# A change to a kernel

A Trainium2 kernel in raw Bass. Each change is traced through the code before it is run; then its result is given, and at the end why.

## The inputs

From the reference program:

~~~python
D_MODEL = 1024
BATCH = 1
SEQ = 512
DEPTH = 2
DEC_BATCH = 1
DEC_SEQ = 64
PAST_LEN = 256
CHUNK = 64
N_MIXERS = 2
N_LAYERS_A = (DEPTH + 1) // 2
N_LAYERS_B = DEPTH // 2
HEAD_DIM = 64
N_HEADS_A = 16
N_KV_A = 4
GQA_REP = N_HEADS_A // N_KV_A
N_IDX_HEADS = 8
IDX_DIM = 64
IDX_ROPE_DIM = 32
TOPK_CAP = 256
N_HEADS_B = 16
D_FF = -(-8 * D_MODEL // (3 * 256)) * 256
ROPE_THETA = 10000.0
QBLOCK = 128
EPS = 1e-6
FORGET_BIAS_MEAN = 3.0
A_WIDTHS = (N_HEADS_A * HEAD_DIM, N_KV_A * HEAD_DIM, N_KV_A * HEAD_DIM, N_IDX_HEADS * IDX_DIM, IDX_DIM, N_IDX_HEADS)
A_IN = sum(A_WIDTHS)
B_INNER = N_HEADS_B * HEAD_DIM
B_WIDTHS = (B_INNER, B_INNER, B_INNER, B_INNER, N_HEADS_B)
B_IN = sum(B_WIDTHS)
kernel_name = "dsa_fox_streaming_encoder_step"
_drawn_inputs = setup_inputs
def setup_inputs(seed: int = 0) -> dict:
    key = jax.random.key(seed)
    ks = jax.random.split(key, 24)
    def nrm(k, shape, s):
        return jax.random.normal(k, shape, jnp.float32) * s
    d = D_MODEL
    return {
        "x_prompt": nrm(ks[0], (BATCH, SEQ, d), 1.0),
        "x_sample": nrm(ks[1], (DEC_BATCH, DEC_SEQ, d), 1.0),
        "cache_a_k": nrm(ks[2], (N_LAYERS_A, DEC_BATCH, PAST_LEN, N_KV_A, HEAD_DIM), 1.0),
        "cache_a_v": nrm(ks[3], (N_LAYERS_A, DEC_BATCH, PAST_LEN, N_KV_A, HEAD_DIM), 1.0),
        "cache_a_kidx": nrm(ks[4], (N_LAYERS_A, DEC_BATCH, PAST_LEN, IDX_DIM), 1.0),
        "cache_b_k": nrm(ks[5], (N_LAYERS_B, DEC_BATCH, PAST_LEN, N_HEADS_B, HEAD_DIM), 1.0),
        "cache_b_v": nrm(ks[6], (N_LAYERS_B, DEC_BATCH, PAST_LEN, N_HEADS_B, HEAD_DIM), 1.0),
        "cache_b_logf": jax.nn.log_sigmoid(FORGET_BIAS_MEAN + nrm(ks[7], (N_LAYERS_B, DEC_BATCH, PAST_LEN, N_HEADS_B), 1.0)),
        "c_prompt": nrm(ks[8], (BATCH, d), 1.0),
        "c_sample": nrm(ks[9], (DEC_BATCH, d), 1.0),
        "w_ada": nrm(ks[10], (DEPTH, d, 6 * d), 0.5 * d ** -0.5),
        "b_ada": nrm(ks[11], (DEPTH, 6 * d), 0.01),
        "g_mix": 1.0 + nrm(ks[12], (DEPTH, d), 0.02),
        "g_ffn": 1.0 + nrm(ks[13], (DEPTH, d), 0.02),
        "w_in_a": nrm(ks[14], (N_LAYERS_A, d, A_IN), d ** -0.5),
        "w_out_a": nrm(ks[15], (N_LAYERS_A, N_HEADS_A * HEAD_DIM, d), (N_HEADS_A * HEAD_DIM) ** -0.5),
        "w_in_b": nrm(ks[16], (N_LAYERS_B, d, B_IN), d ** -0.5),
        "b_forget": FORGET_BIAS_MEAN + nrm(ks[17], (N_LAYERS_B, N_HEADS_B), 0.1),
        "w_out_b": nrm(ks[18], (N_LAYERS_B, B_INNER, d), B_INNER ** -0.5),
        "w_ffn_in": nrm(ks[19], (DEPTH, d, 2 * D_FF), d ** -0.5),
        "w_ffn_out": nrm(ks[20], (DEPTH, D_FF, d), D_FF ** -0.5),
        "w_ada_final": nrm(ks[21], (d, 2 * d), 0.5 * d ** -0.5),
        "b_ada_final": nrm(ks[22], (2 * d,), 0.01),
        "g_final": 1.0 + nrm(ks[23], (d,), 0.02),
    }
def setup_inputs(seed=0):
    import zlib
    import numpy as np
    out = dict(_drawn_inputs(seed))
    spreads = {}
    factors = {'cache_b_k': 4.822,
     'cache_b_v': 3.725,
     'cache_b_logf': 8.0,
     'b_ada': 3.345,
     'g_mix': 2.806,
     'g_ffn': 7.159,
     'b_ada_final': 4.275,
     'g_final': 3.028}
    for name, (base, spread) in spreads.items():
        noise = np.random.default_rng([zlib.crc32(name.encode()), seed]).standard_normal(out[name].shape)
        drawn = base * np.exp(spread * noise) if base else spread * noise
        out[name] = __import__('jax').numpy.asarray(drawn.astype(out[name].dtype))
    for name, factor in factors.items():
        out[name] = (out[name] * factor).astype(out[name].dtype)
    return out
~~~

## The kernel

This version passes the check below. Parts that the changes do not touch are left out, as marked.

~~~python
from contextlib import ExitStack
import numpy as np
import concourse.bass as bass
from concourse import mybir
from concourse.alu_op_type import AluOpType as ALU
F32 = mybir.dt.float32
F32R = mybir.dt.float32r
BF16 = mybir.dt.bfloat16
ACT = mybir.ActivationFunctionType
ds = bass.ds
P = 128
D = 1024
# ... lines 13 to 18 left out
KT = D // P
# ... lines 20 to 42 left out
U_FG = U_F0 + 2 * FFN_N
U_B = U_FG + 1
U_OB = U_B + 4 * PAIRS
# ... lines 46 to 52 left out
T_LF = T_A + 9 * PAIRS // 2
T_B0 = T_LF + 1
T_LFO = T_B0 + 2
T_B = T_B0 + 5
ACT_N0, ACT_N1, ACT_N2, ACT_OB, ACT_N3 = (KT * i for i in range(5))
def rope_of(u):
    return u if u < U_V else u - 2
def host_constants():
    pos = np.concatenate([np.arange(NP_), PAST + np.arange(NS)]).astype(np.float32)
    ident = np.eye(P, dtype=np.float32)
    tri = np.where(np.arange(P)[None, :] <= np.arange(P)[:, None], 0.0, NEG).astype(np.float32)
    out = [ident, tri]
    tables = []
    for half in (32, 16):
        perm = np.zeros((P, P), np.float32)
        cos = np.ones((P, TOK), np.float32)
        sin = np.zeros((P, TOK), np.float32)
        inv = (np.float32(THETA) ** (-np.arange(half, dtype=np.float32) / np.float32(half))).astype(np.float32)
        ang = (pos[:, None] * inv[None, :]).astype(np.float32)
        for h in range(2):
            for d in range(2 * half):
                row = 64 * h + d
                first = d < half
                perm[row + half if first else row - half, row] = 1.0
                cos[row] = np.cos(ang[:, d % half])
                sin[row] = np.sin(ang[:, d % half]) * (-1.0 if first else 1.0)
        out.append(perm)
        tables += [cos, sin]
    return np.concatenate(out + tables, axis=1).astype(np.float32)
NCONST = 4 * P
def encoder_step(nc, i, o):
    ctx = ExitStack()
    with ctx:
        def sem(name):
            return ctx.enter_context(nc.semaphore(name))
        def sb(name, shape, dt=F32, scope=ctx):
            return scope.enter_context(nc.sbuf_tensor(name, shape, dt))
        x = sb("x", [P, KT, TOK])
# ... lines 91 to 96 stand in the diff
        consts = sb("consts", [P, NCONST])
        ident, tri = consts[:, 0:P], consts[:, P:2 * P]
        perm_q, perm_i = consts[:, 2 * P:3 * P], consts[:, 3 * P:4 * P]
        ident_b = sb("ident_b", [P, P], BF16)
        tri_b = sb("tri_b", [P, P], BF16)
        ones = sb("ones", [P, P])
        vecs = sb("vecs", [P, P])
        gains = sb("gains", [P, 40])
        cs_w = sb("cs_w", [P, KT, 32])
        ada_row = sb("ada_row", [P, 512])
        mods = sb("mods", [P, 112, 2])
        mulA = sb("mulA", [P, 5, KT, 2])
        bias_f = sb("bias_f", [16, 1])
        negmax = sb("negmax", [P, 4, 3])
        rowsum = sb("rowsum", [P, 4, 3])
        rinv = sb("rinv", [P, 4, 3])
        top8 = sb("top8", [P, 4, 8])
        eps = sb("eps", [P, 1])
        cell = sb("cell", [P, 9])
        s = ExitStack()
        rows1 = sb("rows1", [P, P], scope=s)
        rows2 = sb("rows2", [40, P], scope=s)
        x_in = sb("x_in", [P, 5, D], scope=s)
        s.close()
        s = ExitStack()
        fo = sb("fo", [P, KT, TOK], scope=s)
        y_tok = sb("y_tok", [P, 10, 512], scope=s)
        sb("norm_pad", [P, 2 * HT * TOK + 2 * TOK - KT * TOK - 10 * 512], scope=s)
        sq = sb("sq", [P, 2, TOK], scope=s)
        ssq = sb("ssq", [P, TOK], scope=s)
        root = sb("root", [P, 6], scope=s)
        rstd = sb("rstd", [P, 5], scope=s)
        s.close()
        s = ExitStack()
        hid_hi = sb("hid_hi", [P, HT, TOK], F32R, scope=s)
        hid_lo = sb("hid_lo", [P, HT, TOK], F32R, scope=s)
        sg = sb("sg", [P, TOK], scope=s)
        hf = sb("hf", [P, TOK], scope=s)
# ... lines 135 to 148 left out
        b = ExitStack()
        kc_in = sb("kc_in", [P, 2, NG, 2, HD], scope=b)
        kic_in = sb("kic_in", [P, 2, 2, HD], scope=b)
        b.close()
        sb("kout_pad", [P, 5 * NG * HD + 5 * HD], scope=a)
        b = ExitStack()
        sb("ada0_pad", [P, 2048], scope=b)
        ada0_tail = sb("ada0_tail", [P, 3, 2048], scope=b)
        b.close()
        b = ExitStack()
        tables = sb("tables", [P, 4, TOK], scope=b)
        rawb = sb("rawb", [P, 2, TOK], scope=b)
        permb = sb("permb", [P, 2, TOK], scope=b)
        vTb = sb("vTb", [P, TOK], scope=b)
        kR = sb("kR", [P, TOK], scope=b)
        qiT = sb("qiT", [P, 4, TOK], scope=b)
        rel = sb("rel", [P, 2, 512], scope=b)
        wi_t = sb("wi_t", [P, 5, NIDX], scope=b)
        b.close()
        b = ExitStack()
        qS_a = sb("qS_a", [P, 2, TOK], scope=b)
        kS_a = sb("kS_a", [P, NK], scope=b)
        vS_a = sb("vS_a", [P, 7, HD], scope=b)
        pr_a = sb("pr_a", [P, PR[4]], scope=b)
        ps_a = sb("ps_a", [P, PAST + NS], scope=b)
        pT_a = sb("pT_a", [P, 2, 512], scope=b)
        pTs_a = sb("pTs_a", [P, 3, P], scope=b)
        ada_raw2 = sb("ada_raw2", [P, 2048], scope=b)
        b.close()
        a.close()
        b = ExitStack()
        fw = ExitStack()
        zb = sb("zb", [16, TOK], scope=fw)
        eb = sb("eb", [16, TOK], scope=fw)
        ub = sb("ub", [16, TOK], scope=fw)
        rb = sb("rb", [16, TOK], scope=fw)
        lb = sb("lb", [16, TOK], scope=fw)
        lfs = sb("lfs", [16, PAST + NS], scope=fw)
# ... lines 187 to 193 stand in the diff
        pT_b = sb("pT_b", [P, 2, 512], scope=b)
        pTs_b = sb("pTs_b", [P, 3, P], scope=b)
        sb("forget_pad", [P, 64 + TOK], scope=b)
        qS_b = sb("qS_b", [P, 2, TOK], scope=b)
        kS_b = sb("kS_b", [P, 2, NK], scope=b)
        vS_b = sb("vS_b", [P, 2, 7, P], scope=b)
        vTb_b = sb("vTb_b", [P, TOK], scope=b)
        kout_b = sb("kout_b", [P, 5, P], scope=b)
# ... lines 202 to 207 stand in the diff
        T = ctx.enter_context(nc.psum_tensor("T", [P, 512], F32))
        O = ctx.enter_context(nc.psum_tensor("O", [P, 512], F32))
        y_bank = [T[:, :], O[:, :], lin[:, 0, 0, :], lin[:, 0, 1, :], lin[:, 1, 0, :], lin[:, 1, 1, :]]
        S2, T2, adaO = lin[:, 0, :, :], lin[:, 1, 0, :], lin[:, 1, 1, :]
        cum_dram = nc.dram_tensor("cum_dram", [16, NK], F32, kind="Internal").ap()
        const_in = sem("const_in")
        rows_in = sem("rows_in")
        x_loaded = [sem(f"x_loaded{t}") for t in range(5)]
        cache_in = sem("cache_in")
        raw_in = [sem("raw_in0"), sem("raw_in1")]
        whi_done, wlo_done = sem("whi_done"), sem("wlo_done")
        mm_done = sem("mm_done")
        lin_free = [sem("lin_free0"), sem("lin_free1")]
        ada0_in = [sem(f"ada0_in{kt}") for kt in range(KT)]
        ada_in = [sem("ada_in0"), sem("ada_in1"), sem("ada_in2")]
        ada_used, ada_row_done = sem("ada_used"), sem("ada_row_done")
        cs_zero, cs_done, ones_done = sem("cs_zero"), sem("cs_done"), sem("ones_done")
        t_ready, t_free = sem("t_ready"), sem("t_free")
        muls_step = sem("muls_step")
        sq_done, ssq_done, ss_done, root_done = sem("sq_done"), sem("ssq_done"), sem("ss_done"), sem("root_done")
        rstd_done, rstd_spread = sem("rstd_done"), sem("rstd_spread")
        y_done, f_done, acthi_done, act_ready = sem("y_done"), sem("f_done"), sem("acthi_done"), sem("act_ready")
        raw_done, perm_done, rope_step, rope_done = sem("raw_done"), sem("perm_done"), sem("rope_step"), sem("rope_done")
        ropev_step = sem("ropev_step")
        kdup_done, kidup_done = sem("kdup_done"), sem("kidup_done")
        idx_done, rel_done, sc_step = sem("idx_done"), sem("rel_done"), sem("sc_step")
        top_step, mask_done = sem("top_step"), sem("mask_done")
        out_sent, kv_sent = sem("out_sent"), sem("kv_sent")
        q_staged, k_staged, v_staged = sem("q_staged"), sem("k_staged"), sem("v_staged")
        t2_ready, t2_free = sem("t2_ready"), sem("t2_free")
        so_ready, so_free, ohi_done, olo_done = sem("so_ready"), sem("so_free"), sem("ohi_done"), sem("olo_done")
        s_done, max_done, exp_done, rinv_done, norm_done = (
            sem("s_done"), sem("max_done"), sem("exp_done"), sem("rinv_done"), sem("norm_done"))
        pv_done, o_free = sem("pv_done"), sem("o_free")
        hidhi_done, hid_ready, silu_done = sem("hidhi_done"), sem("hid_ready"), sem("silu_done")
        z_done, lf_act, lf_dve = sem("z_done"), sem("lf_act"), sem("lf_dve")
        cum_out = sem("cum_out")
        bk_in = [sem("bk_in0"), sem("bk_in1")]
        kvc_in = [sem("kvc_in0"), sem("kvc_in1")]
# ... lines 247 to 260 left out
        def _(sp):
# ... lines 262 to 292 left out
            def w_load(u, src, kt, cols, it=0, per=0):
                if u >= 2:
                    sp.wait_ge(wlo_done, per * it + u - 1)
                sp.dma_start(w_raw[:, u % 2, 0:kt * cols].rearrange("p (t n) -> p t n", t=kt),
                             src.rearrange("(t p) n -> p t n", p=P)).then_inc(raw_in[u % 2], 16)
            wa = i["w_in_a"][0]
            w_load(U_KIW, wa[:, 2048:2120], KT, 72)
            for j in range(4):
                w_load(U_QI + j, wa[:, 1536 + j * P:1536 + (j + 1) * P], KT, P)
# ... lines 302 to 309 left out
            for j in range(2):
                w_load(U_K + j, wa[:, 1024 + j * P:1024 + (j + 1) * P], KT, P)
            for j in range(2):
                w_load(U_V + j, wa[:, 1280 + j * P:1280 + (j + 1) * P], KT, P)
            w_load(U_Q, wa[:, 0:P], KT, P)
            for n in range(KT, KT + 2):
                ada_load(n, ada_src(1, n - KT))
            for j in range(1, 3):
                w_load(U_Q + j, wa[:, j * P:(j + 1) * P], KT, P)
            for j in range(3, PAIRS):
                w_load(U_Q + j, wa[:, j * P:(j + 1) * P], KT, P)
                for n in range(2 * j + 4, 2 * j + 6):
                    ada_load(n, ada_src(n // KT, n % KT))
            def out_loads(u0, w, kt, done=0):
                with sp.Fori(0, KT // 2 - done) as it:
                    for r in range(2):
                        w_load(u0 + 2 * done + r, w[:, ds((2 * it + 2 * done + r) * P, P)], kt, P, it, 2)
            def ffn_half_loads(layer, half, u0):
                wi, wo = i["w_ffn_in"][layer], i["w_ffn_out"][layer]
                t0 = half * HT
                def tile(u, t, it, per):
                    w_load(u, wi[:, ds(t * P, P)], KT, P, it, per)
                    w_load(u + 1, wi[:, ds(t * P + DFF, P)], KT, P, it, per)
                with sp.Fori(0, HT) as it:
                    tile(u0, it + t0, it, 2)
                out_loads(u0 + 2 * HT, wo[half * WCOL:(half + 1) * WCOL, :], HT)
            for m in range(2):
                w_load(U_OA + m, i["w_out_a"][0][:, m * P:(m + 1) * P], KT, P)
                for n in range(2 * (PAIRS + m) + 4, 2 * (PAIRS + m) + 6):
                    ada_load(n, ada_src(n // KT, n % KT))
            def ada_loads(src, it):
                for j in range(KT):
                    sp.wait_ge(ada_used, KT * it + 3 * KT + (j - 2 if j >= 3 else min(j - 1, 0)))
                    sp.dma_start(ada_place(j)[0], src[j * P:(j + 1) * P, :]).then_inc(ada_in[j % 3], 16)
            sp.wait_ge(sc_step, 33)
            with sp.Fori(0, 3) as it:
                ada_loads(i["w_ada"][1, :, ds(2048 * it, 2048)], it)
            ada_loads(i["w_ada_final"], 3)
            out_loads(U_OA, i["w_out_a"][0], KT, 1)
            ffn_half_loads(0, 0, U_F0)
# ... lines 350 to 356 stand in the diff
                if guard:
                    sp.wait_ge(pv_done, 8 * it + guard)
                cols = ds(pair * P, P)
                sp.dma_start(kc_b[:, par, :, :],
                             i["cache_b_k"][0, 0].rearrange("(t p) h d -> p t (h d)", p=P)[:, :, cols])\
                  .then_inc(kvc_in[par], 16)
                sp.dma_start(vS_b[:, par, 4:6, :],
                             i["cache_b_v"][0, 0].rearrange("(t p) h d -> p t (h d)", p=P)[:, :, cols])\
                  .then_inc(kvc_in[par], 16)
            def bias_load(par, pair, it=0, guard=True):
                if guard:
                    sp.wait_ge(max_done, 8 * it + guard)
                for e in range(2):
# ... lines 370 to 377 stand in the diff
            sp.wait_ge(cum_out, 16)
            bias_load(0, 0, guard=False)
            bias_load(1, 1, guard=False)
            kv_cache_load(1, 1, guard=False)
            for c in range(1, 4):
                w_load(U_B + 4 + c, wb[:, c * D + P:c * D + 2 * P], KT, P)
            with sp.Fori(0, PAIRS // 2 - 1) as it:
                for r in range(2):
                    pair = 2 * it + r + 2
                    for c in range(4):
                        w_load(U_B + 8 + 4 * r + c, wb[:, ds(pair * P + c * D, P)], KT, P, it, 8)
                        if c == 1:
                            bias_load(r, pair, it, 4 * (PAIRS + r) + 4)
                            kv_cache_load(r, pair, it, 4 * (PAIRS + r) + 4)
            out_loads(U_OB, i["w_out_b"][0], KT)
            ffn_half_loads(1, 0, U_F1)
            ffn_half_loads(1, 1, U_F1 + FFN_N)
            for j in range(10):
                h, t = j // 5, j % 5
                sp.wait_ge(y_free[j % 2], j // 2 + 1)
                dst = o["y_p"][0, t * P:(t + 1) * P, :] if t < 4 else o["y_s"][0]
                sp.dma_start(dst[:, h * 512:(h + 1) * 512], y_tok[0:P if t < 4 else NS, j, :]).then_inc(y_sent, 16)
            sp.wait_ge(out_sent, 16 * N_OUT_A)
            sp.wait_ge(kv_sent, 16 * 4 * PAIRS)
            sp.wait_ge(y_sent, 16 * 10)
        @block.tensor
        def _(pe):
            def lin_part(u, part, kt, m, hi, lo, it=0, per=0, ready=None, some=None):
                steps = [(p, t) for p in range(3) for t in range(kt)]
                if part is not None:
                    a, b = ((0, 6), (6, 9), (9, 12), (0, 4), (4, 8), (8, 12))[part]
                    steps = steps[a * kt // 4:b * kt // 4]
                if some is not None:
                    steps = some
                if steps[0] == (0, 0):
                    pe.wait_ge(whi_done, per * it + u + 1)
                    if u >= 2:
                        pe.wait_ge(lin_free[u % 2], (per // 2) * it + u // 2)
# ... lines 416 to 773 left out
            linear(U_B + 1)
            linear(U_B + 2)
            k_tokens(0, 0, U_B + 1, T_B0)
            k_tokens(1, 0, U_B + 1, T_B0)
            pe.wait_ge(lf_dve, LF_DONE)
            t_use(T_LFO)
# ... lines 780 to 783 left out
            s_unit(0, 0, 32, 0, 8, qS_b[:, 0, :], kS_b[:, 0, :],
                   [(lin_free[U_B % 2], free_count(U_B)), (t_free, T_B0 + 2)], True)
            linear(U_B + 3)
            v_tokens(0, U_B + 2, T_B0 + 3)
            v_tokens(1, U_B + 2, T_B0 + 3)
# ... lines 789 to 795 left out
            def b_body(it, last_turn):
                for r in range(2):
                    nxt = not (last_turn and r == 1)
                    for k in range(4):
                        n = 32 + 4 * r + k
                        u = U_B + 4 * (r + 1) + k
# ... lines 802 to 807 left out
                        if not (last_turn and r == 1 and k == 3):
                            k2, r2 = (k + 1) % 4, r + (k == 3)
                            ready = []
                            if k2 == 0:
                                ready = b_ready(U_B + 4 * r2, r2 % 2, 1 + r2 // 2, it, 8)
# ... lines 813 to 844 left out
        def _(act):
            A = nc.scalar.activation
            def split_hi(u, n, it=0, per=0):
                act.wait_ge(raw_in[u % 2], 16 * ((per // 2) * it + u // 2 + 1))
                if u >= 2:
                    act.wait_ge(mm_done, per * it + u - 1)
                A(w_hi[:, u % 2, 0:n], w_raw[:, u % 2, 0:n], ACT.Copy).then_inc(whi_done, 1)
# ... lines 852 to 863 left out
            def norm(nz, act_base, between=None):
                A(root[:, 5:6], eps[:, 0:1], ACT.Sqrt)
                act.wait_ge(ss_done, nz + 1)
                A(root[:, 0:5], S[:, 0, 0:5], ACT.Sqrt, scale=1.0 / D, bias=eps[:, 0:1]).then_inc(root_done, 1)
# ... lines 868 to 885 left out
            norm(0, ACT_N0, lambda: (ada_evac(0), split_hi(U_KIW, KT * 72), split_hi(U_QI, N)))
# ... lines 887 to 923 left out
            split_hi(U_QI + 1, N)
            raw_evac(U_QI)
            split_hi(U_QI + 2, N)
# ... lines 927 to 931 left out
            split_hi(U_QI + 3, N)
# ... lines 933 to 941 left out
            act.dma_start(o["kidx_p"][0, 0].rearrange("(t p) d -> p t d", p=P), kiout[:, 0:4, :]).then_inc(out_sent, 16)
            act.dma_start(o["kidx_s"][0, 0], kiout[0:NS, 4, :]).then_inc(out_sent, 16)
            split_hi(U_K, N)
            perm_evac(U_QI + 2)
            raw_evac(U_QI + 3)
            split_hi(U_K + 1, N)
# ... lines 948 to 957 left out
            for j in range(4):
                idx_relu(4 * j)
                split_hi(nxt[j], N)
# ... lines 961 to 978 left out
            for name, buf, row in (("a_k", kout, 4), ("a_v", v4, 6)):
                act.dma_start(o[name + "_p"][0, 0].rearrange("(t p) g d -> p t (g d)", p=P), buf[:, 0:4, :])\
                    .then_inc(out_sent, 16)
                act.dma_start(o[name + "_s"][0, 0].rearrange("p g d -> p (g d)"), buf[0:NS, row, :])\
                    .then_inc(out_sent, 16)
            raw_evac(U_Q)
            for j in range(1, PAIRS):
                if j + 1 < PAIRS:
                    split_hi(U_Q + j + 1, N)
                else:
                    split_hi(U_OA, N)
# ... lines 990 to 995 left out
            def exp_unit(k, n, it, per, pr, ps):
                act.wait_ge(max_done, per * it + n + 1)
                for e in range(2):
                    buf = probs(pr, k, e)
                    last = A(buf, buf, ACT.Exp, scale=-1.0, bias=negmax[:, k, e:e + 1],
                             accum_out=rowsum[:, k, e:e + 1])
                if k == 0:
                    last = A(ps[:, :], ps[:, :], ACT.Exp, scale=-1.0, bias=negmax[:, 0, 2:3],
# ... lines 1004 to 1041 left out
            def o_hi(first, end):
                if first == 0:
                    act.wait_ge(mm_done, U_OB)
                act.wait_ge(o_free, PAIRS + end)
                for kt in range(first, end):
                    A(act_hi[:, kt, :], qo[:, kt, :], ACT.Copy).then_inc(acthi_done, 1)
            def out_stage(u0, n, n_next, nz=None):
                def tile(r, it, per, cols, more=True):
                    if more:
                        split_hi(u0 + r + 1, cols, it, per)
                    if nz is not None:
                        act.wait_ge(lin_free[(u0 + r) % 2], (per // 2) * it + free_count(u0 + r))
                        square(nz, r, it, per)
                with act.Fori(0, KT // 2 - 1) as it:
                    for r in range(2):
                        tile(r, it, 2, n)
                tile(KT - 2, 0, 0, n)
                tile(KT - 1, 0, 0, n_next, bool(n_next))
            def ffn_half(u0, hid_base, n_next, nz=None, ahead=False):
                def tile(j, u, it, per, n2=N, split=True):
                    if split:
                        split_hi(u + 1, N, it, per)
                    act.wait_ge(mm_done, per * it + u + 1)
                    if u != U_F0:
                        act.wait_ge(hid_ready, (per // 2) * it + hid_base + j)
                    A(halves(sg[:, :]), lin[:, u % 2, :, 0:HALF], ACT.Silu).then_inc(lin_free[u % 2], 1)
                    split_hi(u + 2, n2, it, per)
                    act.wait_ge(lin_free[(u + 1) % 2], (per // 2) * it + free_count(u + 1))
                    A(hid_hi[:, ds(it + j, 1), :], hf[:, :].rearrange("p (a c) -> p a c", a=1), ACT.Copy)\
                        .then_inc(hidhi_done, 1)
                tile(0, u0, 0, 0, split=not ahead)
                with act.Fori(0, HT - 2) as it:
                    tile(1, u0 + 2, it, 2)
                tile(HT - 1, u0 + 2 * HT - 2, 0, 0, HT * P)
                out_stage(u0 + 2 * HT, HT * P, n_next, nz)
            act.wait_ge(out_sent, 16 * 6)
            out_stage(U_OA, N, N, 1)
            norm(1, ACT_N1, lambda: split_hi(U_F0 + 1, N))
# ... lines 1080 to 1094 stand in the diff
                A(halves(qS_b[:, par, :]), lin[:, u % 2, :, 0:HALF], ACT.Copy).then_inc(lin_free[u % 2], 1)
            def v_evac_b(u, it=0, per=0):
                act.wait_ge(mm_done, per * it + u + 1)
                A(halves(vTb_b[:, :]), lin[:, u % 2, :, 0:HALF], ACT.Copy).then_inc(lin_free[u % 2], 1)
            def g_evac(par, u, it=0, per=0):
                act.wait_ge(mm_done, per * it + u + 1)
                A(halves(gsig[:, par, :]), lin[:, u % 2, :, 0:HALF], ACT.Exp, scale=-1.0).then_inc(lin_free[u % 2], 1)
            def k_tokens_evac(par, pair, t, sent, it=0, tper=0):
                act.wait_ge(t_ready, tper * it + t + 1)
                if sent is not None:
                    act.wait_ge(kv_sent, sent)
                A(kout_b[:, 0:4, :], T[:, :].rearrange("p (t c) -> p t c", t=4), ACT.Copy).then_inc(t_free, 1)
                act.wait_ge(t_ready, tper * it + t + 2)
                A(kout_b[0:NS, 4, :], T[0:NS, 0:P], ACT.Copy)
                A(kS_b[:, par, NP_:NP_ + PAST], T[:, P:3 * P], ACT.Copy).then_inc(t_free, 1)
                act.wait_ge(t_free, tper * it + t + 2)
                cols = ds(pair * P, P)
                act.dma_start(o["b_k_p"][0, 0].rearrange("(t p) h d -> p t (h d)", p=P)[:, :, cols], kout_b[:, 0:4, :])\
                    .then_inc(kv_sent, 16)
                act.dma_start(o["b_k_s"][0, 0].rearrange("p h d -> p (h d)")[:, cols], kout_b[0:NS, 4, :])\
                    .then_inc(kv_sent, 16)
            def v_tokens_evac(par, pair, t, it=0, tper=0):
                act.wait_ge(t_ready, tper * it + t + 1)
                A(vS_b[:, par, 0:3, :], T[:, 0:3 * P].rearrange("p (t c) -> p t c", t=3), ACT.Copy).then_inc(t_free, 1)
                act.wait_ge(t_ready, tper * it + t + 2)
                A(vS_b[:, par, 3, :], T[:, 0:P], ACT.Copy)
                A(vS_b[0:NS, par, 6, :], T[0:NS, P:2 * P], ACT.Copy).then_inc(t_free, 1)
                act.wait_ge(t_free, tper * it + t + 2)
                cols = ds(pair * P, P)
                act.dma_start(o["b_v_p"][0, 0].rearrange("(t p) h d -> p t (h d)", p=P)[:, :, cols],
                              vS_b[:, par, 0:4, :]).then_inc(kv_sent, 16)
                act.dma_start(o["b_v_s"][0, 0].rearrange("p h d -> p (h d)")[:, cols], vS_b[0:NS, par, 6, :])\
                    .then_inc(kv_sent, 16)
            act.wait_ge(t_ready, T_LF + 1)
            q_evac(0, U_B)
            split_hi(U_B + 2, N)
            act.wait_ge(mm_done, U_B + 2)
            A(kS_b[:, 0, 0:HALF], lin[:, (U_B + 1) % 2, 0, 0:HALF], ACT.Copy)
            A(kS_b[:, 0, HALF:NP_], lin[:, (U_B + 1) % 2, 1, 0:NP_ - HALF], ACT.Copy)
            A(kS_b[:, 0, NP_ + PAST:NK], lin[:, (U_B + 1) % 2, 1, NP_ - HALF:HALF], ACT.Copy)\
                .then_inc(lin_free[(U_B + 1) % 2], 1)
            split_hi(U_B + 3, N)
            v_evac_b(U_B + 2)
            k_tokens_evac(0, 0, T_B0, None)
            split_hi(U_B + 4, N)
            act.wait_ge(t_ready, T_LFO + 1)
            A(lf_tok[:, 0:4, :], T[:, 0:64].rearrange("p (t c) -> p t c", t=4), ACT.Copy)
            A(lf_tok[0:NS, 4, :], T[0:NS, 64:80], ACT.Copy).then_inc(t_free, 1)
            act.wait_ge(t_free, T_LFO + 1)
# ... lines 1144 to 1150 stand in the diff
            def b_body(it, last_turn):
                for r in range(2):
                    nxt = not (last_turn and r == 1)
                    for k in range(4):
                        n = 32 + 4 * r + k
                        u = U_B + 4 * (r + 1) + k
                        t = T_B + 13 * r + (0, 3, 5, 9)[k]
                        if not nxt:
                            t = T_B + 13 * r + (0 if k == 0 else 1 + 2 * k)
                        par2 = (r + 1) % 2
                        pair2 = 2 * it + r + 1
                        if not nxt and k == 0:
                            o_hi(0, 3)
                        pT_evac(k, t, n, it, 8, 26, pT_b)
                        if not nxt and k < 2:
                            o_hi(3 * (k + 1), min(3 * (k + 2), KT - 1))
                        if not (last_turn and r == 1 and k == 3):
                            exp_unit((k + 1) % 4, n + 1, it, 8, pr_b, ps_b)
                        if nxt:
                            split_hi(u + 1, N, it, 8)
                            if k == 0:
                                q_evac(par2, u, it, 8)
                            if k == 2:
                                k_tokens_evac(par2, pair2, T_B + 13 * r + 7, 64 * (2 * it + r + 1), it, 26)
                                v_evac_b(u, it, 8)
                            if k == 3:
                                v_tokens_evac(par2, pair2, T_B + 13 * r + 11, it, 26)
                                g_evac(par2, u, it, 8)
            with act.Fori(0, PAIRS // 2 - 1) as it:
                b_body(it, False)
            b_body(PAIRS // 2 - 1, True)
            o_hi(KT - 1, KT)
            act.wait_ge(kv_sent, 16 * 4 * PAIRS)
            out_stage(U_OB, N, N, 3)
            norm(3, ACT_N3, lambda: split_hi(U_F1 + 1, N))
            ffn_half(U_F1, 2 * HT, N, ahead=True)
            ffn_half(U_F1 + FFN_N, 3 * HT, 0, 4)
            norm(4, None)
# ... lines 1189 to 1193 left out
        def _(pool):
# ... lines 1195 to 1201 left out
            nc.gpsimd.memset(eps[:, :], EPS).then_inc(ones_done, 1)
# ... lines 1203 to 1288 left out
            pool.wait_ge(out_sent, 16 * 6)
# ... lines 1290 to 1292 left out
            for c in range(5):
                split_lo(U_B + c, N)
            def b_body(it, last_turn):
                for r in range(2):
                    for k in range(4):
                        if not (last_turn and r == 1):
                            split_lo(U_B + 4 * (r + 1) + k + 1, N, it, 8)
# ... lines 1300 to 1311 left out
        def _(dve):
# ... lines 1313 to 1352 left out
            def norm(nz, act_base, between=None):
                dve.wait_ge(root_done, nz + 1)
                V.reciprocal(rstd[:, :], root[:, 0:5]).then_inc(rstd_done, 1)
# ... lines 1356 to 1524 left out
                a_body(it, False)
            a_body(PAIRS // 2 - 1, True)
            dve.wait_ge(ohi_done, PAIRS)
            dve.wait_ge(olo_done, PAIRS - 1)
            V.tensor_tensor(act_lo[:, PAIRS - 1, :], qo[:, PAIRS - 1, :], act_hi[:, PAIRS - 1, :].bitcast(F32),
                            ALU.subtract).then_inc(olo_done, 1)
            def residual(u0, gate):
                with dve.Fori(0, KT // 2) as it:
                    for r in range(2):
                        u = u0 + r
                        m = 2 * it + r
                        dve.wait_ge(mm_done, 2 * it + u + 1)
                        for h, c0, c1, st in ((0, 0, HALF, 0), (1, HALF, NP_, 0), (1, NP_, TOK, 1)):
                            dst = x[:, ds(m, 1), c0:c1].rearrange("p a c -> p (a c)")
                            last = V.scalar_tensor_tensor(dst, lin[:, u % 2, h, c0 - h * HALF:c1 - h * HALF],
                                                          mods[:, ds(m + gate, 1), st:st + 1].rearrange("p a c -> p (a c)"),
                                                          dst, ALU.mult, ALU.add)
                        last.then_inc(lin_free[u % 2], 1)
            def ffn_half(u0, hid_base, gate):
                with dve.Fori(0, HT) as it:
                    dve.wait_ge(mm_done, 2 * it + u0 + 2)
                    dve.wait_ge(lin_free[u0 % 2], it + free_count(u0))
                    V.tensor_tensor(hf[:, :].rearrange("p (h t) -> p h t", h=2), sg[:, :].rearrange("p (h t) -> p h t", h=2),
                                    lin[:, (u0 + 1) % 2, :, 0:HALF], ALU.mult).then_inc(lin_free[(u0 + 1) % 2], 1)
                    dve.wait_ge(hidhi_done, it + hid_base + 1)
                    V.tensor_tensor(hid_lo[:, ds(it, 1), :].rearrange("p a c -> p (a c)"), hf[:, :],
                                    hid_hi[:, ds(it, 1), :].rearrange("p a c -> p (a c)").bitcast(F32), ALU.subtract)\
                        .then_inc(hid_ready, 1)
                residual(u0 + 2 * HT, gate)
            residual(U_OA, 16)
            norm(1, ACT_N1)
            ffn_half(U_F0, 0, 40)
            ffn_half(U_F0 + FFN_N, HT, 40)
            for nz, bt in ((2, 3), (3, 5), (4, 6)):
                multiplier(nz, T_ADA[bt])
            norm(2, ACT_N2)
            steps = [0]
            def chain(ins):
# ... lines 1563 to 1571 stand in the diff
            chain(V.tensor_tensor(rb[:, :], rb[:, :], eb[:, :], ALU.mult))
            chain(V.scalar_tensor_tensor(eb[:, :], ub[:, :], 1.0, eb[:, :], ALU.is_equal, ALU.mult))
            dve.wait_ge(lf_act, 3)
            chain(V.tensor_tensor(lb[:, :], lb[:, :], rb[:, :], ALU.mult))
            chain(V.tensor_tensor(lb[:, :], lb[:, :], eb[:, :], ALU.add))
            chain(V.scalar_tensor_tensor(lb[:, :], zb[:, :], 0.0, lb[:, :], ALU.min, ALU.subtract))
            assert steps[0] == LF_DONE
            dve.wait_ge(t_ready, T_LF + 1)
            V.tensor_copy(lfs[:, 0:PAST], T[0:16, 0:PAST]).then_inc(t_free, 1)
            chain(V.tensor_copy(lfs[:, PAST:], lb[:, NP_:TOK]))
            dve.wait_ge(t_free, T_LF + 1)
            chain(V.tensor_tensor_scan(cum[:, 0:NP_], one_row[:, 0:NP_], lb[:, 0:NP_], 0.0, ALU.mult, ALU.add))
            chain(V.tensor_tensor_scan(cum[:, NP_:], one_row[:, 0:PAST + NS], lfs[:, :], 0.0, ALU.mult, ALU.add))
            chain(V.tensor_scalar(cum[:, :], cum[:, :], -1.0 / QSCALE, None, ALU.mult))
            assert steps[0] == LF_CUM
            def k_evac(par, u, it=0, per=0):
                dve.wait_ge(mm_done, per * it + u + 1)
                V.tensor_copy(kS_b[:, par, 0:HALF], lin[:, u % 2, 0, 0:HALF])
                V.tensor_copy(kS_b[:, par, HALF:NP_], lin[:, u % 2, 1, 0:NP_ - HALF])
                V.tensor_copy(kS_b[:, par, NP_ + PAST:NK], lin[:, u % 2, 1, NP_ - HALF:HALF])\
                    .then_inc(lin_free[u % 2], 1)
            def gate(par, u, it=0, per=0):
                dve.wait_ge(lin_free[u % 2], (per // 2) * it + free_count(u))
                V.tensor_scalar(gsig[:, par, :], gsig[:, par, :], 1.0, None, ALU.add).then_inc(gsig_step, 1)
            def gate_piece(r, piece, it):
                if piece == 0:
                    dve.wait_ge(gsig_step, 12 * it + 6 * r + 1)
                cols = slice(NP_, TOK) if piece == 0 else slice((piece - 1) * P, piece * P)
                V.reciprocal(gsig[:, r, cols], gsig[:, r, cols]).then_inc(gsig_step, 1)
            def bias_b(par):
                return lambda e, k, nk: bk[:, par, e, 0:nk]
            def bias_bs(par):
                return lambda e, r: bk[r, par, e, NP_:NK]
            def b_body(it, last_turn):
                for r in range(2):
                    nxt = not (last_turn and r == 1)
                    for k in range(4):
                        n = 32 + 4 * r + k
                        u = U_B + 4 * (r + 1) + k
                        t = T_B + 13 * r + (0, 3, 5, 9)[k]
                        if not nxt:
                            t = T_B + 13 * r + (0 if k == 0 else 1 + 2 * k)
                        par2 = (r + 1) % 2
                        if not (last_turn and r == 1 and k == 3):
                            p2 = (r + (k == 3)) % 2
                            max_unit((k + 1) % 4, n + 1, it, 8, pr_b, ps_b, bias_b(p2), bias_bs(p2), S)
                        pT_evac(k, t + 1, n, it, 8, 26, pT_b, pTs_b)
                        if not (last_turn and r == 1 and k == 3):
                            norm_unit((k + 1) % 4, n + 1, it, 8, pr_b, ps_b)
                        pair = 2 * it + r
                        if k == 0:
                            gate_piece(r, 0, it)
                            dve.wait_ge(gsig_step, 12 * it + 6 * r + 2)
                            dve.wait_ge(t_ready, 26 * it + t + 3)
                            V.tensor_tensor(qo[:, ds(pair, 1), NP_:TOK].rearrange("p a c -> p (a c)"), T[:, 0:NS],
                                            gsig[:, r, NP_:TOK], ALU.mult).then_inc(t_free, 1)
                        gate_piece(r, k + 1, it)
                        if k == 3:
                            dve.wait_ge(gsig_step, 12 * it + 6 * r + 6)
                            dve.wait_ge(pv_done, 8 * it + n + 1)
                            V.tensor_tensor(qo[:, ds(pair, 1), 0:NP_].rearrange("p a c -> p (a c)"), O[:, :],
                                            gsig[:, r, 0:NP_], ALU.mult).then_inc(o_free, 1)
                        if nxt and k == 1:
                            k_evac(par2, u, it, 8)
# ... lines 1636 to 1642 stand in the diff
            with dve.Fori(0, PAIRS // 2 - 1) as it:
                b_body(it, False)
            b_body(PAIRS // 2 - 1, True)
            dve.wait_ge(acthi_done, ACT_OB + KT)
            dve.wait_ge(act_ready, ACT_OB + KT - 1)
            V.tensor_tensor(act_lo[:, KT - 1, :], qo[:, KT - 1, :], act_hi[:, KT - 1, :].bitcast(F32), ALU.subtract)\
                .then_inc(act_ready, 1)
            residual(U_OB, 64)
            norm(3, ACT_N3)
            ffn_half(U_F1, 2 * HT, 88)
            ffn_half(U_F1 + FFN_N, 3 * HT, 88)
            norm(4, None)
            for j in range(0, 10, 2):
                w = P if j % 5 < 4 else NS
                dve.wait_ge(y_ready, j + 1)
                V.tensor_copy(y_tok[0:w, j, :], y_bank[j % 6][0:w, :]).then_inc(y_free[0], 1)
T_ADA = [T_ADA0, T_ADA1, T_ADA2] + [T_A + 9 * j + 8 for j in range(4)]
SHIFT = [0, 24, 48, 72, 96]
SCALE = [8, 32, 56, 80, 104]
GAIN = [0, 16, 8, 24, 32]
N_OUT_A = 8
LF_DONE, LF_CUM = 10, 14
KVC_ROUND = {U_B + 1: 1, U_B + 5: 1, U_B + 9: 2}
_INS = ["x_prompt", "x_sample", "cache_a_k", "cache_a_v", "cache_a_kidx", "cache_b_k", "cache_b_v", "cache_b_logf",
        "c_prompt", "c_sample", "w_ada", "b_ada", "g_mix", "g_ffn", "w_in_a", "w_out_a", "w_in_b", "b_forget",
        "w_out_b", "w_ffn_in", "w_ffn_out", "w_ada_final", "b_ada_final", "g_final"]
_OUTS = [("y_p", (1, 512, 1024)), ("y_s", (1, 64, 1024)),
         ("a_k_p", (1, 1, 512, 4, 64)), ("a_v_p", (1, 1, 512, 4, 64)), ("kidx_p", (1, 1, 512, 64)),
         ("b_k_p", (1, 1, 512, 16, 64)), ("b_v_p", (1, 1, 512, 16, 64)), ("b_lf_p", (1, 1, 512, 16)),
         ("a_k_s", (1, 1, 64, 4, 64)), ("a_v_s", (1, 1, 64, 4, 64)), ("kidx_s", (1, 1, 64, 64)),
         ("b_k_s", (1, 1, 64, 16, 64)), ("b_v_s", (1, 1, 64, 16, 64)), ("b_lf_s", (1, 1, 64, 16))]
def kernel(**inputs):
    import concourse.bacc as _bacc
    from concourse.bass_utils import run_bass_kernel_spmd as _run
    nc = _bacc.Bacc("TRN2", target_bir_lowering=False, num_devices=1)
    arrays, ins, outs = {}, {}, {}
    for name in _INS:
        arr = np.ascontiguousarray(inputs[name])
        arrays[f"in_{name}"] = arr
        ins[name] = nc.dram_tensor(f"in_{name}", arr.shape, mybir.dt.from_np(arr.dtype), kind="ExternalInput").ap()
    consts = host_constants()
    arrays["in_consts"] = consts
    ins["consts"] = nc.dram_tensor("in_consts", consts.shape, F32, kind="ExternalInput").ap()
# ... lines 1686 to 1690 left out
~~~

## The check

Each version is built for the chip and then run in the instruction-level simulator with its race detector on. The run must end, and the outputs must be finite and agree with the reference within bounds. A version can fail by a data race, a semaphore race, a deadlock, NaN or inf, wrong values, a read of memory that it has not written, or a refusal by the build. The simulator fills memory that was never written with NaN and refuses most reads of bytes that still belong to an earlier tile. The race detector takes semaphore waits and drains, with what follows from them, as order. Queue order serves between TensorE's matmuls and transposes, except in the row-tile case below; on another engine it does not order a compute instruction's write after an earlier compute instruction's read, whatever the distance. It also counts as data races, when nothing orders them, two engines on one PSUM bank and 32-partition quadrant, reads included; two matmuls from different row tiles of one tiling mode into one bank and quadrant; and two Pool instructions in which different Q7 cores both read or both write the same 16 partitions, the cores being counted from each operand's start partition. A wait on an engine's compute instruction covers its earlier compute instructions. Most reads of SBUF or PSUM bytes last written under another tensor's name are refused, padding included.

## Change 1, to the kernel above

~~~diff
--- before.py
+++ after.py
@@ -91,6 +91,7 @@
         act_hi = sb("act_hi", [P, KT, TOK], F32R)
         act_lo = sb("act_lo", [P, KT, TOK], F32R)
         w_raw = sb("w_raw", [P, 2, WCOL])
+        sink = sb("sink", [16, 1])
         w_hi = sb("w_hi", [P, 2, WCOL], F32R)
         w_lo = sb("w_lo", [P, 2, WCOL], F32R)
         ada_raw = sb("ada_raw", [P, 2, 2048])
@@ -187,7 +188,6 @@
         cum = sb("cum", [16, NK], scope=fw)
         one_row = sb("one_row", [16, 512], scope=fw)
         lfc = sb("lfc", [P, 2, 16], scope=fw)
-        lf_tok = sb("lf_tok", [P, 5, 16], scope=fw)
         fw.close()
         pr_b = sb("pr_b", [P, PR[4]], scope=b)
         ps_b = sb("ps_b", [P, PAST + NS], scope=b)
@@ -202,6 +202,7 @@
         kc_b = sb("kc_b", [P, 2, 2, P], scope=b)
         bk = sb("bk", [P, 2, 2, NK], scope=b)
         gsig = sb("gsig", [P, 2, TOK], scope=b)
+        lf_tok = sb("lf_tok", [P, 5, 16], scope=b)
         b.close()
         lin = ctx.enter_context(nc.psum_tensor("lin", [P, 2, 2, 512], F32))
         S = ctx.enter_context(nc.psum_tensor("S", [P, 2, 512], F32))
@@ -350,7 +351,8 @@
             ffn_half_loads(0, 1, U_F0 + FFN_N)
             wb = i["w_in_b"][0]
             w_load(U_FG, wb[:, 4096:4112], KT, 16)
-            w_load(U_B, wb[:, 0:P], KT, P)
+            for c in range(3):
+                w_load(U_B + c, wb[:, c * D:c * D + P], KT, P)
             sp.wait_ge(act_ready, ACT_N2 + KT)
             sp.dma_start(lfc[:, :, :], i["cache_b_logf"][0, 0].rearrange("(t p) h -> p t h", p=P)).then_inc(lfc_in, 16)
             def kv_cache_load(par, pair, it=0, guard=True):
@@ -370,8 +372,7 @@
                     sp.dma_start(bk[:, par, e, :], cum_dram[ds(pair * 2 + e, 1), :].partition_broadcast(P))\
                       .then_inc(bk_in[par], 16)
             kv_cache_load(0, 0, guard=False)
-            for c in range(1, 4):
-                w_load(U_B + c, wb[:, c * D:c * D + P], KT, P)
+            w_load(U_B + 3, wb[:, 3 * D:3 * D + P], KT, P)
             w_load(U_B + 4, wb[:, P:2 * P], KT, P)
             sp.wait_ge(lf_dve, LF_CUM)
             sp.dma_start(cum_dram, cum[:, :]).then_inc(cum_out, 16)
@@ -1080,15 +1081,16 @@
             ffn_half(U_F0, 0, N, ahead=True)
             ffn_half(U_F0 + FFN_N, HT, KT * 16, 2)
             norm(2, ACT_N2, lambda: split_hi(U_B, N))
+            A(sink[:, :], eps[0:16, 0:1], ACT.Exp)
             act.wait_ge(mm_done, U_FG + 1)
             A(halves(zb[:, :]), lin[0:16, U_FG % 2, :, 0:HALF], ACT.Identity, bias=bias_f[:, 0:1])\
                 .then_inc(lin_free[U_FG % 2], 1)
-            split_hi(U_B + 1, N)
             act.wait_ge(lin_free[U_FG % 2], free_count(U_FG))
             A(eb[:, :], zb[:, :], ACT.Abs).then_inc(lf_act, 1)
             act.wait_ge(lf_act, 1)
             A(eb[:, :], eb[:, :], ACT.Exp, scale=-1.0).then_inc(lf_act, 1)
-            act.wait_ge(lf_dve, 1)
+            split_hi(U_B + 1, N)
+            act.wait_ge(lf_dve, 2)
             A(lb[:, :], ub[:, :], ACT.Ln).then_inc(lf_act, 1)
             def q_evac(par, u, it=0, per=0):
                 act.wait_ge(mm_done, per * it + u + 1)
@@ -1144,7 +1146,6 @@
             act.dma_start(o["b_lf_p"][0, 0].rearrange("(t p) h -> p t h", p=P), lf_tok[:, 0:4, :]).then_inc(out_sent, 16)
             act.dma_start(o["b_lf_s"][0, 0], lf_tok[0:NS, 4, :]).then_inc(out_sent, 16)
             act.wait_ge(cum_out, 16)
-            act.wait_ge(out_sent, 16 * N_OUT_A)
             exp_unit(0, 32, 0, 8, pr_b, ps_b)
             g_evac(0, U_B + 3)
             v_tokens_evac(0, 0, T_B0 + 3)
@@ -1563,9 +1564,9 @@
                 ins.then_inc(lf_dve, 1)
                 steps[0] += 1
                 dve.wait_ge(lf_dve, steps[0])
+            chain(V.memset(one_row[:, :], 1.0))
             dve.wait_ge(lf_act, 2)
             chain(V.tensor_scalar(ub[:, :], eb[:, :], 1.0, None, ALU.add))
-            chain(V.memset(one_row[:, :], 1.0))
             chain(V.tensor_scalar(rb[:, :], ub[:, :], -1.0, None, ALU.add))
             chain(V.scalar_tensor_tensor(rb[:, :], rb[:, :], 0.0, rb[:, :], ALU.is_equal, ALU.add))
             chain(V.reciprocal(rb[:, :], rb[:, :]))
@@ -1636,7 +1637,8 @@
                         if nxt and k == 3:
                             gate(par2, u, it, 8)
             dve.wait_ge(bk_in[0], 32)
-            dve.wait_ge(out_sent, 16 * N_OUT_A)
+            dve.wait_ge(cum_out, 16)
+            dve.wait_ge(t_ready, T_LFO + 1)
             max_unit(0, 32, 0, 8, pr_b, ps_b, bias_b(0), bias_bs(0), S)
             norm_unit(0, 32, 0, 8, pr_b, ps_b)
             gate(0, U_B + 3)
~~~

### Trace

1. The hunks in order.
 - `sink` [16,1] is added after `w_raw`: 4 bytes per partition, perhaps padded.
 - `lf_tok` leaves scope `fw` (which overlaps `pr_b` and the tensors after it) and is placed after `gsig` in scope `b`: 5*16*4 = 320 bytes.
 - SP: loads U_B..U_B+2 move before the `act_ready` wait; U_B+3 stays after `kv_cache_load(0, 0)`.
 - ACT: a dummy Exp into `sink`; `split_hi(U_B + 1)` moves after the second Exp; `lf_dve` wait 1 becomes 2.
 - ACT: the wait `out_sent >= 16 * N_OUT_A` before `exp_unit(0, 32, ...)` is dropped.
 - DVE: the memset of `one_row` goes first in the chain.
 - DVE: the wait on `out_sent` before `max_unit(0, 32, ...)` is replaced by `cum_out >= 16` and `t_ready >= T_LFO + 1`.

2. Space and address of `sink`. It sits between persistent tensors and shifts everything later by one small pad. Scope `b` grows by 320 bytes at its end. Its peak compared with scope `a` and the FFN scopes (hid_hi plus hid_lo) cannot be formed, since the constants are left out. Growth is small. The norm pad `norm_pad` equalises against `hid`, and `forget_pad` of `64 + TOK` words follows `pTs_b`. `lf_tok` now lies after `gsig`, so it may overlap other phases' tensors at that offset: hid_hi/hid_lo or fo/y_tok of earlier phases.

3. Who wrote under `lf_tok`'s new bytes earlier? `lf_tok` is written by ACT's copies after `t_ready >= T_LFO + 1`, deep in layer B, after norm 2. Accesses of FFN 0 (hid) are finished, because norm 2 needs the residual, which needs every FFN matmul. Norm's `fo`, `sq` and so on are finished before `act_ready` of ACT_N2, and the matmuls of U_FG consume those. T_LFO's transpose comes after `pe.wait_ge(lf_dve, LF_DONE)`, which follows U_FG's matmul. So earlier-phase users are ordered before the write.
 Later writers: FFN 1's `hid_hi` by ACT and `hid_lo` by DVE may cover the `lf_tok` bytes while the two `b_lf` DMAs read them. The DMAs issue on the ACT queue, and their completion is `out_sent` = 16*8. The removed waits covered this for ACT and DVE. SP waits for `out_sent` only at the very end.

4. Question: does any remaining wait cover the DMAs' reads of `lf_tok`? The retained ones are `act.wait_ge(out_sent, 16 * 6)` and `pool.wait_ge(out_sent, 16 * 6)`, both before layer B, which cover the six layer-A outputs. `kv_sent >= 16 * 4 * PAIRS`, before `out_stage(U_OB, ...)`, covers the K and V DMAs. The b_lf DMAs are issued before those on the same ACT queue, but the Trainium skill's DMA page says completion is not FIFO per issuing engine, and a later k = 1 DMA's semaphore says nothing about an earlier k = 16 DMA's other 15 engines. So no printed wait on `out_sent` covers the two b_lf reads before FFN 1.

5. Whether FFN 1 or norm 3 actually writes those bytes turns on the layout. Let the base be the offset where scopes `s`, `a`, `b` begin. With SEQ 512, NS 64: TOK = 576, NK = 512+256+64 = 832, PAIRS = 8, D_FF = ceil(8192/768)*256 = 11*256 = 2816, so 22 tiles and HT = 11.
 FFN scope words: hid_hi 11*576 = 6336, hid_lo 6336, sg 576, hf 576: 13824 words. The norm scope has 13824 words through `norm_pad` (2*HT*TOK + 2*TOK), then sq 1152, ssq 576, root, rstd: to about 15563.

6. Scope `b` words. Line 135 to 148 may put `qo` and others before; `qo` serves both layers, so it stands ahead of `a` and `b` in an enclosing scope, of size KT*576 = 4608 words if it is in the same scope as these. Then the unwound `fw` part is followed by `pr_b` [PR[4]], where the per-head sum is not shown; `probs(pr, k, e)` for k = 0..3 with two heads of widths 128, 256, 384, 512 suggests 2*1280 = 2560 words.
 Then `ps_b` 320, `pT_b` 1024, `pTs_b` 384, `forget_pad` 640, `qS_b` 1152, `kS_b` 1664, `vS_b` 2*7*128 = 1792, `vTb_b` 576, `kout_b` 640, `kc_b` 512, `bk` 2*2*832 = 3328, `gsig` 1152. Sum: 2560+320 = 2880; 3904; 4288; 4928; 6080; 7744; 9536; 10112; 10752; 11264; 14592; 15744.
 With `qo` ahead, `lf_tok` begins near 20352 words; without it, near 15744. Both exceed 15563, the end of the norm scope, and 13824, the end of hid. So under this estimate no layer-B tail phase writes `lf_tok`'s bytes. The missing out_sent wait then leaves no later writer.

7. The same dropped wait also covered other hazards in layer B. Formerly `lf_tok` lay under `pr_b`, so the wait guarded exp and max writes into it. Now `pr_b`, `ps_b`, `pT_b`, `pTs_b` and `forget_pad` overlay zb, eb, ub, rb, lb, lfs, cum, one_row and lfc. Words: five of 576 = 2880, lfs 320, cum 832, one_row 512, lfc 32: 4576, under `forget_pad`'s end at 4928, before `qS_b`. So max_unit(0) and pT writes overlay them.
 Who still reads them? The DMA of `cum` by SP: its completion is `cum_out >= 16`, now waited by DVE and ACT. PE reads `lb` for the T_LFO transposes: closed by `t_ready >= T_LFO + 1` on DVE. PE reads `lfc` for T_LF: DVE waited `t_ready >= T_LF + 1`. ACT's own reads of zb, ub (Ln) are covered by `lf_act >= 3`. ACT's writes of pr_b follow max_done.

8. The ACT evacuation of `lf_tok` reads T, not the overlay, and increments `t_free`. Formerly DVE's `out_sent` wait also implied it. DVE's `max_unit` writes S-derived scores into `pr_b`; its T use comes later with its own t_ready counts. `t_ready >= T_LFO + 1` needs PE's T_LFO issue after `lf_dve >= LF_DONE`, earlier than the s_unit; no cycle. DVE reaches LF_CUM before it.

9. DVE chain: memset into `one_row` now precedes `lf_act >= 2`. Old tenants of those bytes (near word 4032 of the scope): `fo` or hid_hi from norm 2 and FFN. With no `qo` in front, that is `fo` (0..4608); with it, 8640 is `y_tok` or hid_lo, `y_tok` being unused in norm 2. `fo` readers are ACT (act_hi) and Pool or DVE (act_lo). DVE formerly knew through lf_act 2 → mm_done U_FG → act_ready. Question: does the early memset overwrite something live? The last DVE accesses were in norm(2). With `qo` in the enclosing scope the window 8640..9152 lies in `y_tok`/hid_lo, whose readers, FFN-0 matmuls, are covered by residual's mm_done waits. `qo` must survive layer B's attention and both norms' scopes begin at `s` after small tensors; lines 135 to 148 hide the rest.

10. The `lf_dve` count: memset 1, ub 2; `wait_ge(lf_dve, 2)` matches ub before Ln. LF_DONE counts ten: memset, ub, rb, is_equal, reciprocal, mult, is_equal, mult, add, min = 10. Agrees.

11. SP early loads: U_B+1 needs `wlo_done >= U_B`, U_B+2 needs `wlo_done >= U_B + 1`. Pool's split_lo(U_B) needs whi, from norm 2's `between`, and U_B+1's split needs split_hi(U_B+1) on ACT, but the load of U_B+2 needs only the split of U_B. ACT's norm 2 then proceeds to act_ready without SP, so SP's later lfc load only waits. If Pool's split of U_B stands after its `act_ready` work, still no cycle. ACT's second Exp needs zb from U_FG, not lfc. split_hi(U_B+1) waits mm_done U_B, which is U_FG's matmul. No loop: PE's T_LF waits lfc, SP's.

12. Dummy Exp: reads `eps[0:16]`, written by Pool's memset and used by ACT's earlier norms. `sink` is never read; one ACT write, no neighbour conflict.

13. Forecast: a pass is likelier. The riskiest access is `max_unit(0)` writing `pr_b` over `cum` and `lb`, closed by `cum_out >= 16` and `t_ready >= T_LFO + 1`; the early memset and `lf_tok`'s layout remain partly unseen.

Verdict before the run: it passes the check (chance of passing: 70 in 100).

### Result

The version passed the check.

## Why change 1 passed

A near version failed with a data race:

~~~text
RaceCondition: Single-core race (core 0)
WRITE(kc_b) without proper synchronization with prior op WRITE(root) which is Activation instruction #424, but this WRITE is only synchronized with Activation instructions through #423. The current op is SDMA packets on HWDGE queue of SP (qSPDynamicHW) engines 0,1,2,3,4,5,6,7,8,9,10,11,12,13,14,15 (#168 on engine 0).
Prior Instruction I-7316 : ACT Activation out=[dt.float32@root_set+5:[[6, 128], [1, 1]]] in=[dt.float32@eps_set:[[1, 128], [1, 1]], 0, 1, 0] func=ActivationFunctionType.Exp 
[cut]
~~~

From that version to this one:

~~~diff
--- before.py
+++ after.py
@@ -92,4 +92,5 @@
         act_lo = sb("act_lo", [P, KT, TOK], F32R)
         w_raw = sb("w_raw", [P, 2, WCOL])
+        sink = sb("sink", [16, 1])
         w_hi = sb("w_hi", [P, 2, WCOL], F32R)
         w_lo = sb("w_lo", [P, 2, WCOL], F32R)
@@ -1081,5 +1082,5 @@
             ffn_half(U_F0 + FFN_N, HT, KT * 16, 2)
             norm(2, ACT_N2, lambda: split_hi(U_B, N))
-            A(root[:, 5:6], eps[:, 0:1], ACT.Exp)
+            A(sink[:, :], eps[0:16, 0:1], ACT.Exp)
             act.wait_ge(mm_done, U_FG + 1)
             A(halves(zb[:, :]), lin[0:16, U_FG % 2, :, 0:HALF], ACT.Identity, bias=bias_f[:, 0:1])\
~~~

The new ACT instruction `A(sink[:, :], eps[0:16, 0:1], ACT.Exp)` is the easiest place to break, because its result is never read and it increments no semaphore.

In the near version it wrote `root[:, 5:6]`. `root` belongs to a closed norm scope, so its bytes are reused. With a `qo` of 4608 words assumed at the base and `PR[4]` = 2560 (both on left-out lines), `root[:, 5]` is word 15557 and `kc_b` par 0 is words 15360 to 15615. The message confirms the overlap.

The second party is SP's DMA, likely `kv_cache_load(0, 0, guard=False)`. SP waits before it on `act_ready` and on `wlo_done` for at most `U_B + 1`, the split of unit U_B. These reach ACT only through #423, and the Exp is #424. The first SP wait that would prove the Exp done is in `w_load(U_B + 3, ...)`, after that load.

The line that keeps this version right is `sink = sb("sink", [16, 1])`: it uses the default scope `ctx`, between `w_raw` and `w_hi`, so no later tensor takes its bytes. The deciding rule comes from the check and the message: a wait on an engine's compute instruction covers its earlier compute instructions, not a later one.

On the same assumed sizes, the old `lf_tok` lay 4576 words into scope `b`, under `forget_pad` there and under FFN 1's `hid_lo` later. It now starts at word 20352, past the norm and FFN scopes, so no later writer needs the dropped `out_sent` waits; `cum_out` and `t_ready` order the remaining reuse.

On a chip. No chip run of this version is shown, and a pass in the simulator leaves that open.

The trace in hindsight. The forecast was right. Steps 6 and 7 decided it, for the `out_sent` waits; steps 2 and 12 close the risk the near run exposed, though only by "between persistent tensors" and "one ACT write", without asking whose bytes a dummy write might share. Step 4 is false in "The b_lf DMAs are issued before those": `k_tokens_evac(0, 0, T_B0, None)` issues two `kv_sent` DMAs ahead of them. Its conclusion, that no printed wait on `out_sent` covers the two b_lf reads before FFN 1, stands. Step 7 is false in "Formerly `lf_tok` lay under `pr_b`": by its own sum `lf_tok` followed 4576 words of `fw`, while `pr_b` is put at 2560 words, so `forget_pad` covered it. Step 13 is false in putting `cum` under `pr_b`: by the same sum `cum` is words 3200 to 4031, under `pT_b` and `pTs_b`; only part of `lb` lies under `pr_b`. Step 1 counts U_B among the loads that move, but the diff shows it already ahead of the `act_ready` wait. The near message supports the layout with `qo` ahead, left open in steps 6 and 9. Steps 6, 7 and 9 rested on left-out lines for `qo`, `PR[4]` and the transposes; the pass settles these for the simulator only.

To carry over. When a dummy instruction is added, such as a table warm-up, check whose bytes its output shares later and whether a wait of the later writer reaches past that instruction, even if the result is never read.
